# A change to a kernel

A Trainium2 kernel in raw Bass. Each change is traced through the code before it is run; then its result is given, and at the end why.

## The inputs

From the reference program:

~~~python
D_MODEL = 1024
BATCH = 1
SEQ = 256
DEPTH = 2
GRID_W = 64
CTX_LEN = 256
RET_HEADS = 4
RET_QK_HEAD = 128
RET_V_HEAD = 256
RET_QK_WIDTH = RET_HEADS * RET_QK_HEAD
RET_V_WIDTH = RET_HEADS * RET_V_HEAD
CONV_WIDTH = 1024
CONV_TAPS = 3
D_FF = 2816
CHUNK = 128
N_MOD = 9
ROPE_BASE = 10000.0
NORM_EPS = 1e-6
IN_SECTIONS = (RET_QK_WIDTH, RET_V_WIDTH, RET_QK_WIDTH, RET_V_WIDTH, CONV_WIDTH, CONV_WIDTH, CONV_WIDTH, D_MODEL, D_MODEL)
IN_WIDTH = 2 * RET_QK_WIDTH + 2 * RET_V_WIDTH + 3 * CONV_WIDTH + 2 * D_MODEL
KV_WIDTH = RET_QK_WIDTH + RET_V_WIDTH
kernel_name = "hybrid_retention_shortconv_macaron_dit"
_drawn_inputs = setup_inputs
def setup_inputs(seed: int = 0) -> dict:
    key = jax.random.key(seed)
    ks = jax.random.split(key, 20)
    def nrm(k, shape, scale=1.0):
        return jax.random.normal(k, shape, jnp.float32) * scale
    base_decay = jnp.log1p(-jnp.power(2.0, -5.0 - jnp.arange(RET_HEADS, dtype=jnp.float32)))
    return {
        "x": nrm(ks[0], (BATCH, SEQ, D_MODEL)),
        "c": nrm(ks[1], (BATCH, D_MODEL)),
        "ctx": nrm(ks[2], (BATCH, CTX_LEN, D_MODEL)),
        "c_ctx": nrm(ks[3], (D_MODEL,)),
        "norm_w": 1.0 + nrm(ks[4], (DEPTH, 3, D_MODEL), 0.05),
        "w_mod": nrm(ks[5], (DEPTH, D_MODEL, N_MOD * D_MODEL), 0.3 * D_MODEL ** -0.5),
        "b_mod": nrm(ks[6], (DEPTH, N_MOD * D_MODEL), 0.02),
        "ffn1_w_up": nrm(ks[7], (DEPTH, D_MODEL, 2 * D_FF), D_MODEL ** -0.5),
        "ffn1_w_down": nrm(ks[8], (DEPTH, D_FF, D_MODEL), D_FF ** -0.5),
        "w_in": nrm(ks[9], (DEPTH, D_MODEL, IN_WIDTH), D_MODEL ** -0.5),
        "ret_log_decay": base_decay[None, None, :] * (1.0 + nrm(ks[10], (DEPTH, 2, RET_HEADS), 0.05)),
        "conv_w": nrm(ks[11], (DEPTH, CONV_TAPS, CONV_WIDTH), CONV_TAPS ** -0.5),
        "w_ret_out": nrm(ks[12], (DEPTH, RET_V_WIDTH, D_MODEL), RET_V_WIDTH ** -0.5),
        "w_conv_out": nrm(ks[13], (DEPTH, CONV_WIDTH, D_MODEL), CONV_WIDTH ** -0.5),
        "w_out": nrm(ks[14], (DEPTH, D_MODEL, D_MODEL), D_MODEL ** -0.5),
        "ffn2_w_up": nrm(ks[15], (DEPTH, D_MODEL, 2 * D_FF), D_MODEL ** -0.5),
        "ffn2_w_down": nrm(ks[16], (DEPTH, D_FF, D_MODEL), D_FF ** -0.5),
        "final_norm_w": 1.0 + nrm(ks[17], (D_MODEL,), 0.05),
    }
def setup_inputs(seed=0):
    import zlib
    import numpy as np
    out = dict(_drawn_inputs(seed))
    spreads = {}
    factors = {'c_ctx': 3.007, 'norm_w': 2.982}
    for name, (base, spread) in spreads.items():
        noise = np.random.default_rng([zlib.crc32(name.encode()), seed]).standard_normal(out[name].shape)
        drawn = base * np.exp(spread * noise) if base else spread * noise
        out[name] = __import__('jax').numpy.asarray(drawn.astype(out[name].dtype))
    for name, factor in factors.items():
        out[name] = (out[name] * factor).astype(out[name].dtype)
    return out
~~~

## The kernel

This version passes the check below. Parts that the changes do not touch are left out, as marked.

~~~python
import math
from contextlib import ExitStack
import numpy as np
import concourse.bass as bass
from concourse import mybir
F32 = mybir.dt.float32
F32R = mybir.dt.float32r
ACT = mybir.ActivationFunctionType
ALU = mybir.AluOpType
AXX = mybir.AxisListType.X
P = 128
D = 1024
KT = D // P
NX = 256
NC = 256
DEPTH = 2
# ... lines 17 to 59 left out
HALF = 256
# ... lines 61 to 64 left out
        self.bank, self.use = bank, use
class Stage:
    def __init__(self, kind, layer, T, which=0):
        self.kind, self.layer, self.T, self.which = kind, layer, T, which
        self.segs = T // NX
        self.cols = slice(0, T)
        self.split = 0
# ... lines 72 to 81 left out
    def acc(self, bank):
        self.uses[bank] += 1
        return Acc(bank, self.uses[bank])
# ... lines 85 to 100 left out
def plan():
    p = Plan()
    def stage(kind, layer, T, units, operands=0, which=0):
# ... lines 104 to 108 left out
        if s.wide and kind in ("up", "q", "g", "conv", "gates"):
# ... lines 110 to 121 left out
    for layer in range(DEPTH):
        last = layer == DEPTH - 1
# ... lines 124 to 163 left out
    for at, s in enumerate(p.stages):
        after = p.stages[at + 1] if at + 1 < len(p.stages) else None
# ... lines 166 to 172 left out
        elif s.kind in ("up", "k"):
# ... lines 174 to 182 left out
        elif s.kind == "ret":
# ... lines 184 to 205 left out
            after.acc.append(p.acc(1 if small else 0))
            s.hs[3] = p.acc(3)
        elif s.kind == "g":
            for c in range(s.early, s.n):
                s.acc.append(p.acc(c if s.wide else c % 4))
        elif s.kind in ("conv", "gates"):
            s.acc = []
            for c in range(s.n):
                totals(s.u + c, 1)
                s.acc.append(p.acc(c % (8 if s.wide and s.kind == "conv" else 4)))
        elif s.rows:
            if s.kind == "out":
                s.ht = [p.acc(4 + i) for i in range(4)]
            s.acc = [p.acc(4 + i) for i in range(4)]
            if s.kind == "down":
                s.rest_acc = p.acc(0)
            if s.kind == "out":
                after.halves = [p.hn, p.hn + 1]
                p.hn += 2
        elif s.kind in ("down", "out"):
# ... lines 226 to 232 stand in the diff
                    if c == 0:
                        s.acc.append(p.acc(n % 4))
            totals(s.u + (KT - s.split) * pt, s.split * pt)
            order = [(n, None) for n in range(KT - s.split)]
            for h in range(2):
                order += [(n, h) for n in range(KT - s.split, KT)]
# ... lines 239 to 250 stand in the diff
    user, uses = {}, {}
    for s in p.stages:
        rows = s.layer == DEPTH - 1 and s.T == NX
        for c in range(s.n):
            u = s.u + c
            slot = (u + (rows and s.kind in ("up", "down"))) % SLOTS
            if s.kind in ("v", "g"):
# ... lines 258 to 262 left out
            elif rows and s.kind == "down" and JF - 8 <= c < JF - 4:
# ... lines 264 to 268 left out
def build(nc, x, c, ctx_in, c_ctx, norm_w, w_mod, b_mod, up1, down1, w_in, log_decay, conv_w,
# ... lines 270 to 282 left out
    Y = place("Y", [P, KT, 2, 512], F32R)
    zone = cursor[0]
    cursor[0] += 98304
    Z = place("Z", [P, JF, 2, 512], F32R, zone)
# ... lines 287 to 302 left out
    M = place("M", [P, KT, 2, 512], F32R, zone + 65536)
    PARTS = place("PARTS", [P, 2, 2, 512], F32, zone + 90112)
# ... lines 305 to 313 left out
    S = place("S", [P, JF, 2, 512], F32, zone)
# ... lines 315 to 320 left out
    SQACC = place("SQACC", [P, 512])
    RB = place("RB", [P, 512])
    CV = place("CV", [P, 512])
# ... lines 324 to 328 left out
    ONES = place("ONES", [P, P])
# ... lines 330 to 341 left out
    with es:
        B = [es.enter_context(nc.psum_tensor(f"bank{i}", [P, 512], F32)) for i in range(8)]
        def sem(name):
            return es.enter_context(nc.semaphore(name))
        raw_landed = [sem(f"raw_landed{s}") for s in range(SLOTS + 5)]
        mod_landed = [sem(f"mod_landed{s}") for s in range(2)]
        drained = [sem(f"drained{b}") for b in range(8)]
        wm_landed = [sem(f"wm_landed{b}") for b in range(16)]
        c_landed, vec_landed, keep_landed, lg_landed, mixc_landed = (
            sem("c_landed"), sem("vec_landed"), sem("keep_landed"), sem("lg_landed"), sem("mixc_landed"))
        x_landed = [sem("x_landed"), sem("ctx_landed")]
        gate_done, half_copied, taken = sem("gate_done"), sem("half_copied"), sem("taken")
        gates_set, gate_rows, final_landed = sem("gates_set"), sem("gate_rows"), sem("final_landed")
        ht_turned, row_done, xrow_done, xsq_done, ssb_done = (
            sem("ht_turned"), sem("row_done"), sem("xrow_done"), sem("xsq_done"), sem("ssb_done"))
# ... lines 357 to 364 stand in the diff
            sem("sq_done"), sem("sqsum_done"), sem("ss_done"), sem("rb_done"))
        y_done, yhi_done, ylo_done, amul_done, gate_set = (
            sem("y_done"), sem("yhi_done"), sem("ylo_done"), sem("amul_done"), sem("gate_set"))
        rot_landed = [sem("k_swapped"), sem("q_swapped")]
        rope_part, rope_done = sem("rope_part"), sem("rope_done")
        kq_hi, kq_lo = sem("kq_hi"), sem("kq_lo")
        v_hi, v_lo, p_hi, p_lo = sem("v_hi"), sem("v_lo"), sem("p_hi"), sem("p_lo")
        exp_done, dec_part, dec_done = sem("exp_done"), sem("dec_part"), sem("dec_done")
        score_done, ov_done, osq_done, osum_done, on_done = (
            sem("score_done"), sem("ov_done"), sem("osq_done"), sem("osum_done"), sem("on_done"))
        hss_done, hrb_done = sem("hss_done"), sem("hrb_done")
        half_row_done, half_scaled, half_base_done = (
            sem("half_row_done"), sem("half_scaled"), sem("half_base_done"))
        mod_step, mod_fin, mod_sum, mods_ready = (
            sem("mod_step"), sem("mod_fin"), sem("mod_sum"), sem("mods_ready"))
        small_set, vec_turned, x_turned = (
            sem("small_set"), sem("vec_turned"), sem("x_turned"))
        c_turned, sc_wide, wm_used, cols_done, mods0_done = (
            sem("c_turned"), sem("sc_wide"), sem("wm_used"), sem("cols_done"), sem("mods0_done"))
        x_summed, ctx_summed, x_rooted, x_inverse, diag_done, rb0_done = (
            sem("x_summed"), sem("ctx_summed"), sem("x_rooted"), sem("x_inverse"), sem("diag_done"), sem("rb0_done"))
        xn_done, full_done, y0_hi, y0_lo = (
            sem("xn_done"), sem("full_done"), sem("y0_hi"), sem("y0_lo"))
        left_done, right_done, out_stored = sem("left_done"), sem("right_done"), sem("out_stored")
# ... lines 389 to 423 left out
        HCOLS = (slice(0, HALF), slice(HALF, 2 * HALF))
        def drain_wait(eng, acc):
            eng.wait_ge(drained[acc.bank], acc.use)
        def bank_wait(eng, acc):
            if acc.use > 1:
                eng.wait_ge(drained[acc.bank], acc.use - 1)
        def prob(part, h, t):
            x, c = ((PXR, PCR), (PXH, PCH), (PXL, PCL))[part]
# ... lines 432 to 434 left out
        def unit_words(u):
            for s in stages:
                if s.u <= u < s.u + s.n:
                    short = s.kind == "down" and not s.rows and (u - s.u) % 3 == 2
                    return (JF - 2 * KT) * P if short else UW
            return UW
        def piece_index(sec, k):
            return KT * (sec - 2) + k
# ... lines 443 to 449 stand in the diff
                slot = pl.slot[u]
                if pl.prior[u] is not None:
                    sp.wait_ge(unit_done, pl.prior[u] + 1)
                dst = raw_weights(u)
                if slot < SLOTS:
                    dst = dst.rearrange("p (k n) -> p k n", k=src.shape[1])
# ... lines 456 to 543 left out
        def _(pe):
            mm = nc.tensor.matmul
# ... lines 546 to 550 left out
            def wide_unit(u, bank, X, cols, operands):
                pe.wait_ge(hi_done, u + 1)
# ... lines 553 to 556 left out
                pe.wait_ge(lo_done, u + 1)
                for k in range(KT):
                    ins = mm(bank[:, 0:HALF], wblock(u, 1, k), X[:, k, 0, cols], start=False, stop=(k == KT - 1))
                ins.then_inc(unit_done, 1)
            def mod_total(u):
                if u in pl.totals:
                    sec = pl.totals[u]
                    bank_wait(pe, pl.total_acc[sec])
                    pe.wait_ge(mod_fin, 8 * (sec - 1))
                    mm(B[5][:, 0:64], CK[:, CK_QS:CK_QS + P], MR[:], start=True, stop=True).then_inc(mod_sum, 1)
            def unit(s, cc, acc, X, k0=0, nk=KT, first=True, end=True, operands=None):
                u = s.u + cc
                mod_total(u)
                if first:
                    bank_wait(pe, acc)
                if s.wide:
                    return wide_unit(u, B[acc.bank], X, s.cols, operands)
                pe.wait_ge(lo_done, u + 1)
                for kk in range(nk):
                    if operands is not None:
                        pe.wait_ge(oplo_done, operands + k0 + kk + 1)
                    ins = block_mm(B[acc.bank][:, 0:s.T], u, kk, X, k0 + kk, s.cols,
                                   first and kk == 0, end and kk == nk - 1)
                ins.then_inc(unit_done, 1)
            def first_products(s, h, cols, k, units):
                y = KT * s.halves[h]
                pe.wait_ge(yhi_done, y + k + 1)
                for cc in units:
                    for part in range(2):
                        mm(B[cc][:, cols], wblock(s.u + cc, part, k), Y[:, k, 0, cols],
                           start=(k == 0 and part == 0), stop=False)
                pe.wait_ge(ylo_done, y + k + 1)
                for cc in units:
                    ins = mm(B[cc][:, cols], wblock(s.u + cc, 0, k), Y[:, k, 1, cols],
                             start=False, stop=(k == KT - 1))
# ... lines 592 to 598 stand in the diff
                pe.wait_ge(lo_done, s.u + 3)
# ... lines 600 to 613 stand in the diff
                into = halves2(B[bank][:])
                mm(into, X[:, k, 0, TCOLS[t]], w[0], start=(k == 0), stop=False)
                mm(into, X[:, k, 0, TCOLS[t]], w[1], start=False, stop=False)
                return mm(into, X[:, k, 1, TCOLS[t]], w[0], start=False, stop=(k == s.n - 1))
            def row_product_half(s, k, t, c, e, X, bank):
                w = [weights(s.u + k, part) for part in range(2)]
                w = [halves2(a[:, 512 * c:512 * c + 512]) if pl.slot[s.u + k] < SLOTS else a[:, c, :, :] for a in w]
                into = halves2(B[bank][:])[:, 0, :]
                mm(into, X[:, k, 0, TCOLS[t]], w[0][:, e, :], start=(e == 1 and k == s.n - 4), stop=False)
                mm(into, X[:, k, 0, TCOLS[t]], w[1][:, e, :], start=False, stop=False)
                return mm(into, X[:, k, 1, TCOLS[t]], w[0][:, e, :], start=False, stop=(k == s.n - 1))
            def last_bank(s, X, operands):
                row_product(s, s.n - 5, 1, 1, X, s.acc[3].bank).then_inc(unit_done, 1)
                bank_wait(pe, s.rest_acc)
                for e, acc in enumerate((s.acc[3], s.rest_acc)):
                    for k in range(s.n - 4, s.n):
                        ins = row_product_half(s, k, 1, 1, e, X, acc.bank)
                        if e == 1:
                            ins.then_inc(unit_done, 1)
                    if e == 0:
                        ins.then_inc(half_row_done, 1)
            def row_stage(s, X, operands, between=None):
                last = s.n - 5
                for k in range(last):
                    pe.wait_ge(lo_done, s.u + k + 1)
                    pe.wait_ge(oplo_done, operands + k + 1)
                    for i in range(4):
                        if k == 0:
                            bank_wait(pe, s.acc[i])
                        ins = row_product(s, k, i // 2, i % 2, X, s.acc[i].bank)
                    ins.then_inc(unit_done, 1)
                for i in range(4):
# ... lines 646 to 648 left out
                    for k in range(last, s.n):
                        if i == 0:
                            pe.wait_ge(lo_done, s.u + k + 1)
                            pe.wait_ge(oplo_done, operands + k + 1)
                        ins = row_product(s, k, i // 2, i % 2, X, s.acc[i].bank)
                        if i == 3:
                            ins.then_inc(unit_done, 1)
# ... lines 656 to 667 left out
            def row_units(s, t, between=None):
                if t == 0:
                    for cc in range(4):
                        bank_wait(pe, s.acc[cc])
                        pe.wait_ge(lo_done, s.u + cc + 1)
                for k in range(KT):
# ... lines 674 to 676 left out
                    for cc in range(4):
                        hi, lo = wblock(s.u + cc, 0, k), wblock(s.u + cc, 1, k)
                        if k:
                            mm(B[cc][:, TCOLS[t]], lo, Y[:, k, 0, TCOLS[t]], start=False, stop=False)
                        ins = mm(halves2(B[cc][:])[:, :, TCOLS[t]], hi, Y[:, k, :, TCOLS[t]],
                                 start=(k == 0), stop=(k == KT - 1))
                        if k == 0:
                            mm(B[cc][:, TCOLS[t]], lo, Y[:, k, 0, TCOLS[t]], start=False, stop=False)
                        if t == 1 and k == KT - 1:
                            ins.then_inc(unit_done, 1)
            def keep_clock(n, bank=6):
                for _ in range(n):
                    mm(B[bank][:, 0:P], ONES[:], ONES[:], start=True, stop=True)
            def sumsq(s, h):
# ... lines 691 to 700 stand in the diff
            ident = CK[:, CK_ID:CK_ID + P]
            pe.wait_ge(c_landed, 32)
            nc.tensor.transpose(B[6][:, 0:2 * KT], CROWS[:], ident[0:2 * KT, 0:2 * KT]).then_inc(c_turned, 1)
            keep_clock(6, 3)
            for s in stages:
                T = s.T
                if s.kind == "ada":
                    up_s = follows(s)
                    def modulation(b):
                        g, sec = b // 4, 1 - b % 4 // 2
                        acc = s.rows[g][sec]
                        if b % 2 == 0:
                            bank_wait(pe, acc)
                        pe.wait_ge(wm_landed[b], 16)
                        for kk in range(4):
                            ins = mm(B[acc.bank][32 * kk:32 * kk + 32, 0:GROUP], SCW[:, 4 * (b % 2) + kk, :],
                                     WM[b][:, kk, :], start=(b % 2 == 0), stop=(b % 2 == 1),
                                     tile_position=(0, 32 * kk))
                        ins.then_inc(wm_used, 1)
                    def columns(g, sec):
                        acc = s.cols_acc[g][sec]
                        bank_wait(pe, acc)
# ... lines 723 to 727 left out
                    def first_units(ks, units):
                        for cc in units:
                            if 0 in ks:
                                bank_wait(pe, up_s.acc[cc])
                                pe.wait_ge(lo_done, up_s.u + cc + 1)
                        for k in ks:
# ... lines 734 to 739 left out
                            for cc in units:
                                ins = mm(B[cc][:], HI[cc][:, k * P:(k + 1) * P], Y[:, k, 1, :],
                                         start=False, stop=(k == KT - 1))
                                if k == KT - 1:
                                    ins.then_inc(unit_done, 1)
                    for half in range(2):
                        pe.wait_ge(x_landed[half], 16)
                        for k in range(KT):
                            if half == 0:
                                bank_wait(pe, s.turn[k])
# ... lines 750 to 754 left out
                    bank_wait(pe, s.vec_acc)
# ... lines 756 to 765 left out
                    bank_wait(pe, s.rb_acc)
                    pe.wait_ge(diag_done, 4)
                    mm(B[6][:], ONES[:], DIAG[:], start=True, stop=True).then_inc(rb0_done, 1)
# ... lines 769 to 804 left out
                elif s.kind in ("up", "k"):
                    before = stages[stages.index(s) - 1]
# ... lines 807 to 833 left out
                elif s.kind == "ret":
# ... lines 835 to 842 left out
                    def scores(h):
                        for half in range(2):
                            acc = s.sc[h, half]
                            bank_wait(pe, acc)
# ... lines 847 to 850 left out
                        if not small:
                            bank_wait(pe, s.sc[h, 2])
# ... lines 853 to 856 left out
                    def outputs(h):
# ... lines 858 to 861 left out
                        for e in range(s.nO):
                            pe.wait_ge(p_lo, s.score + s.nP * h + 2 + e)
                            bank_wait(pe, s.pv[h, e])
# ... lines 865 to 874 left out
                    def head_sumsq(h):
                        pe.wait_ge(osum_done, s.hh + h + 1)
                        bank_wait(pe, s.hs[h])
# ... lines 878 to 898 left out
                elif s.kind == "gates":
                    for cc in range(s.n):
                        ready = {2: s.o - 2 * KT, 3: s.o - KT}.get(cc)
                        unit(s, cc, s.acc[cc], (Y, Y, R, C)[cc % 4], operands=ready)
                        if s.wide and cc in (8, 12, 16, 20):
                            i = cc // 4 - 2
                            a = follows(s).ht[i]
                            bank_wait(pe, a)
# ... lines 907 to 915 left out
                elif s.kind in ("down", "out"):
                    X, pt = (Z, 3) if s.kind == "down" else (M, 1)
                    nx = follows(s)
                    for n in range(KT - s.split):
                        for part in range(pt):
                            nk = min(KT, JF - KT * part)
                            ready = s.o - (JF if s.kind == "down" else KT) if n == 0 else None
                            unit(s, n * pt + part, s.acc[n], X, KT * part, nk, part == 0, part == pt - 1, ready)
                    tail = range(s.u + (KT - s.split) * pt, s.u + s.n)
# ... lines 925 to 934 stand in the diff
                            for kk in range(nk):
                                ins = block_mm(bank, u, kk, X, KT * part + kk, cols,
# ... lines 937 to 946 stand in the diff
            split_at = [0]
            def split_upto(u):
                while split_at[0] <= min(u, last_u - 1):
                    v = split_at[0]
                    split_at[0] += 1
                    act.wait_ge(raw_landed[pl.slot[v]], pl.landed[v])
                    A(weights(v, 0), raw_weights(v), ACT.Copy).then_inc(hi_done, 1)
# ... lines 954 to 957 left out
                        act.wait_ge(mod_step, 2 * (i - 1))
                    layer, within = sec // SECTIONS, sec % SECTIONS
                    act.dma_start(MODRAW[i % 2][:], w_mod[layer][k * P:(k + 1) * P, within * UW:(within + 1) * UW]
                                  ).then_inc(mod_landed[i % 2], 16)
            def step(u):
                split_upto(u + LEAD)
# ... lines 964 to 970 stand in the diff
                    dst = SQACC[:, cols]
                elif n == KT - 1:
                    dst = CV[:, cols]
                else:
                    if n > 2:
                        act.wait_ge(sqsum_done, s.add[n - 2, None])
                    dst = TMP[:, n % 2, cols]
                A(dst, H[:, n, cols], ACT.Square).then_inc(sq_done, 1)
            def root(s, h):
                cols, acc = HCOLS[h], s.ss_acc[h]
                act.wait_ge(ss_done, s.halves[h] + 1)
                A(RB[:, cols], B[4][:, 0:HALF], ACT.Sqrt, bias=EPST[:, 0:1], scale=1.0 / D).then_inc(drained[acc.bank], 1)
            def y_hi(s, h, ks):
                cols = HCOLS[h]
                which = 2 * s.which if s.kind == "up" else 1
                shift = MODS[:, SECTIONS * s.layer + 3 * which, h, :]
                for k in ks:
                    act.wait_ge(y_done, KT * s.halves[h] + k + 1)
                    A(Y[:, k, 0, cols], TMP[:, k % 4, cols], ACT.Identity, bias=shift[:, k:k + 1]).then_inc(yhi_done, 1)
            def upper_half(s, cc, dst):
                act.wait_ge(unit_done, s.u + cc + 1)
# ... lines 992 to 998 left out
            def row_square(r, t, c):
# ... lines 1000 to 1003 left out
                A(halves2(CV[:]), xrow(t, c), ACT.Square, accum_out=SS4[:, 2 * t + c:2 * t + c + 1]).then_inc(xsq_done, 1)
# ... lines 1005 to 1017 left out
            def y_rows(s, t, ks):
                for k in ks:
                    act.wait_ge(y_done, KT * s.halves[t] + k + 1)
                    A(Y[:, k, 0, TCOLS[t]], TMP[:, k % 4, 0:P], ACT.Copy).then_inc(yhi_done, 1)
# ... lines 1022 to 1033 left out
            def mix_load(s):
                if s.kind == "k":
                    act.wait_ge(unit_done, s.u)
# ... lines 1037 to 1050 left out
            A(SC[:].rearrange("p c k -> p (c k)"), B[6][:, 0:2 * KT], ACT.Silu).then_inc(drained[6], 1)
# ... lines 1052 to 1058 left out
            for s in stages:
# ... lines 1060 to 1099 left out
                elif s.kind == "up":
                    for cc in range(s.n):
# ... lines 1102 to 1115 left out
                        elif cc % 2 == 0:
                            act.wait_ge(unit_done, s.u + cc + 1)
                            if j > 1:
                                drain_wait(act, s.acc[2 * (j - 2) + 1])
                            A(TMP[:, o % 2, cols], B[s.acc[cc].bank][:, cols], ACT.Silu
                              ).then_inc(drained[s.acc[cc].bank], 1)
# ... lines 1122 to 1127 left out
                elif s.rows and s.kind == "out":
                    nx = follows(s)
# ... lines 1130 to 1147 left out
                elif s.rows:
# ... lines 1149 to 1151 left out
                    for t in range(2):
# ... lines 1153 to 1157 left out
                        else:
                            for e in range(2):
                                act.wait_ge(xrow_done, 8 + e)
                                act.wait_ge(xsq_done, 7 + e)
                                A(CV[:, 0:HALF], xrow(1, 1)[:, e, :], ACT.Square, accum_out=SSQ[:, e:e + 1]).then_inc(xsq_done, 1)
# ... lines 1163 to 1171 left out
                elif s.kind in ("down", "out"):
                    pt = 3 if s.kind == "down" else 1
                    nx = follows(s)
                    for n in range(KT - s.split):
                        for part in range(pt):
                            step(s.u + n * pt + part)
                        square(s, n, None, s.acc[n])
                    tail = KT - s.split
                    for u in range(s.u + tail * pt, s.u + s.n):
                        mod_loads(u)
# ... lines 1182 to 1195 stand in the diff
                    dst = KTT if s.kind == "k" else QTT
                    for cc in range(4):
                        step(s.u + cc)
                        if s.kind == "q" and cc == 1:
                            swapped(s.layer, 0, KTT, stages[stages.index(s) - 1].acc)
                        if s.wide:
                            upper_half(s, cc, TMP[:, cc, HALF:2 * HALF])
                            continue
                        act.wait_ge(unit_done, s.u + cc + 1)
                        A(dst[:, cc, cols], B[s.acc[cc].bank][:, cols], ACT.Copy, scale=scale
                          ).then_inc(drained[s.acc[cc].bank], 1)
                elif s.kind == "v":
# ... lines 1208 to 1210 left out
                    for cc in range(8):
# ... lines 1212 to 1226 left out
                        if cc % 4 == 3:
                            act.wait_ge(unit_done, s.u + cc + 1)
                            for tt in range(4):
                                b = s.acc[4 * (cc // 4) + tt].bank
                                A(VR[s.layer][cc // 4][:, :, tt, :], B[b][:].rearrange("p (a n) -> p a n", a=2), ACT.Copy
                                  ).then_inc(drained[b], 1)
                        if cc == 4:
                            value_hi(s, 0)
                elif s.kind == "ret":
                    def head_out(h):
                        for e in range(s.nO):
                            act.wait_ge(ov_done, s.ov + s.nO * h + e + 1)
                            A(O[:, 2 * h:2 * h + 2, e * NX:(e + 1) * NX],
                              B[s.pv[h, e].bank][:].rearrange("p (a b) -> p a b", a=2), ACT.Copy
                              ).then_inc(drained[s.pv[h, e].bank], 1)
# ... lines 1242 to 1247 left out
                    def head_root(h):
# ... lines 1249 to 1252 left out
                        A(RB[:, cols], B[b][:, cols], ACT.Sqrt, bias=EPST[:, 0:1], scale=1.0 / DV
                          ).then_inc(drained[b], 1)
# ... lines 1255 to 1325 left out
                elif s.kind == "gates":
                    for cc in range(s.n):
# ... lines 1328 to 1360 left out
                        elif role == 1:
                            act.wait_ge(unit_done, s.u + cc + 1)
                            if n:
                                act.wait_ge(prod_done, s.pr + n)
                            A(CV[:, cols], B[s.acc[cc].bank][:, cols], ACT.Sigmoid
                              ).then_inc(drained[s.acc[cc].bank], 1)
# ... lines 1367 to 1372 left out
        def _(dve):
# ... lines 1374 to 1376 left out
            def split_upto(u):
                while split_at[0] <= min(u, last_u - 1):
                    v = split_at[0]
                    split_at[0] += 1
                    dve.wait_ge(hi_done, v + 1)
                    V_.tensor_tensor(weights(v, 1), raw_weights(v), weights(v, 0).bitcast(F32), ALU.subtract).then_inc(lo_done, 1)
# ... lines 1383 to 1393 left out
            def mod_reduce(sec):
                dve.wait_ge(mod_step, 2 * KT * (sec - 1))
                for r in range(4):
# ... lines 1397 to 1401 left out
                    V_.tensor_reduce(MR[:, 16 * r:16 * r + 16], MT[:].rearrange("p (b k) -> p b k", k=32),
                                     AXX, ALU.add).then_inc(mod_fin, 1)
            def mod_store(sec):
# ... lines 1405 to 1414 left out
                ins.then_inc(drained[5], 1)
# ... lines 1416 to 1432 left out
            def add_square(s, n, h=None):
                cols = s.cols if h is None else HCOLS[h]
                dve.wait_ge(sq_done, s.sq[n, h])
                if s.add[n, h] > 1:
                    dve.wait_ge(sqsum_done, s.add[n, h] - 1)
                square = CV[:, cols] if n == KT - 1 else TMP[:, n % 2, cols]
                V_.tensor_tensor(SQACC[:, cols], SQACC[:, cols], square, ALU.add).then_inc(sqsum_done, 1)
            norm_count, gate_count = [0], [0]
            def norm_scale(s):
# ... lines 1442 to 1445 left out
                for cond in range(2):
                    V_.scalar_tensor_tensor(AMUL[:, cond, :], section(s.layer, 3 * which + 1)[:, cond, :], 1.0, w,
                                            ALU.add, ALU.mult).then_inc(amul_done, 1)
            def reciprocal(s, h):
                n = s.halves[h]
                drain_wait(dve, s.ss_acc[h])
# ... lines 1452 to 1458 stand in the diff
                def y_lo(k):
                    dve.wait_ge(yhi_done, y + k + 1)
                    V_.scalar_tensor_tensor(Y[:, k, 1, cols], TMP[:, k % 4, cols], shift[:, h, k:k + 1],
                                            Y[:, k, 0, cols].bitcast(F32), ALU.add, ALU.subtract).then_inc(ylo_done, 1)
                for k in range(KT):
                    if k >= 4:
                        dve.wait_ge(ylo_done, y + k - 3)
                    V_.scalar_tensor_tensor(TMP[:, k % 4, cols], H[:, k, cols], AMUL[:, h, k:k + 1], RB[:, cols],
# ... lines 1467 to 1472 stand in the diff
                mods_wait(SECTIONS * s.layer + sec)
                gate_count[0] += 1
                V_.tensor_scalar(GATE[:], section(s.layer, sec), factor, None, ALU.mult).then_inc(gate_set, 1)
                dve.wait_ge(gate_set, gate_count[0])
            def residual(s, n, acc, h=None, to=0):
                for cond in range(s.segs) if h is None else (h,):
                    cols = HCOLS[cond]
                    src = cols if h is None else HCOLS[to]
# ... lines 1481 to 1486 stand in the diff
                V_.tensor_copy(gate_row(r, c).rearrange("p a (b q) -> p a b q", b=2), rows[:, c, :, :, :]).then_inc(dense, 1)
            def row_residual(s, r, t, c):
                i = 2 * t + c
                acc, part = s.acc[i], PARTS[:, c, :, HALF:2 * HALF]
                if i < 3:
                    dve.wait_ge(row_done, 3 * r + i + 1)
                else:
                    dve.wait_ge(unit_done, s.u + s.n)
                V_.tensor_tensor(part, halves2(B[acc.bank][:]), gate_row(r, c), ALU.mult).then_inc(drained[acc.bank], 1)
                drain_wait(dve, acc)
                V_.tensor_tensor(xrow(t, c), part, xrow(t, c), ALU.add).then_inc(xrow_done, 1)
            def last_residual(s, e):
                part, x = PARTS[:, 1, :, HALF:2 * HALF], xrow(1, 1)
                if e == 0:
                    dve.wait_ge(half_row_done, 1)
                    V_.tensor_tensor(part, halves2(B[s.acc[3].bank][:]), gate_row(1, 1), ALU.mult).then_inc(half_scaled, 1)
                    dve.wait_ge(half_scaled, 1)
                    V_.tensor_tensor(x, part, x, ALU.add).then_inc(xrow_done, 1)
                else:
                    dve.wait_ge(xrow_done, 8)
                    dve.wait_ge(unit_done, s.u + s.n)
# ... lines 1508 to 1510 left out
                    V_.tensor_tensor(x[:, 1, :], part[:, 1, :], x[:, 1, :], ALU.add).then_inc(xrow_done, 1)
            def row_inverse(r, t):
                dve.wait_ge(xroot_done, 2 * r + t + 1)
                V_.reciprocal(RT4[:, t:t + 1], RT4[:, t:t + 1]).then_inc(xinv_done, 1)
            def xn_rows(t):
# ... lines 1516 to 1518 left out
                V_.tensor_scalar(halves2(SQACC[:]), xrow(t, 0), RT4[:, t:t + 1], None, ALU.mult).then_inc(xn_left, 1)
# ... lines 1520 to 1539 left out
            def merge(s, cc, src, dst=None):
                dve.wait_ge(half_copied, s.hc + cc + 1)
                acc = s.acc[cc]
                V_.tensor_tensor(src if dst is None else dst, B[acc.bank][:, 0:HALF], src, ALU.add
                                 ).then_inc(drained[acc.bank], 1)
# ... lines 1545 to 1553 left out
            V_.memset(ONES[:], 1.0).then_inc(small_set, 1)
# ... lines 1555 to 1560 left out
            for s in stages:
                T, cols = s.T, s.cols
                if s.kind == "ada":
                    def mods0(g, sec):
# ... lines 1565 to 1569 left out
                        V_.tensor_tensor(MODS[:, sec, :, 2 * g:2 * g + 2],
                                         B[acc.bank][:, 0:4].rearrange("p (m c) -> p c m", c=2),
                                         both(VT[:, at:at + 2]), ALU.add).then_inc(drained[acc.bank], 1)
# ... lines 1573 to 1645 left out
                elif s.kind == "up":
                    for cc in range(s.n):
# ... lines 1648 to 1659 left out
                        elif cc % 2 == 1:
                            if cc > 1:
                                operand_lo(s, o - 1, Z)
                            dve.wait_ge(unit_done, u + 1)
                            drain_wait(dve, s.acc[cc - 1])
                            V_.tensor_tensor(TMP[:, 2 + o % 2, cols], B[s.acc[cc].bank][:, cols], TMP[:, o % 2, cols],
                                             ALU.mult).then_inc(drained[s.acc[cc].bank], 1)
                        mod_work(u)
                    operand_lo(s, s.o + JF - 1, Z)
                elif s.rows and s.kind == "out":
                    nx = follows(s)
# ... lines 1671 to 1709 left out
                elif s.kind in ("down", "out"):
                    pt = 3 if s.kind == "down" else 1
                    nx = follows(s)
                    set_gate(s)
                    for n in range(KT - s.split):
                        for part in range(pt):
                            step(s.u + n * pt + part)
                            if part < pt - 1:
                                mod_work(s.u + n * pt + part)
                        dve.wait_ge(unit_done, s.u + (n + 1) * pt)
                        residual(s, n, s.acc[n]).then_inc(drained[s.acc[n].bank], 1)
                        if 0 < n < KT - 1:
                            add_square(s, n)
                        mod_work(s.u + n * pt + pt - 1)
                    tail = KT - s.split
                    for u in range(s.u + tail * pt, s.u + s.n):
# ... lines 1726 to 1744 stand in the diff
                        if s.wide:
                            merge(s, cc, TMP[:, cc, HALF:2 * HALF], QTT[:, cc, cols])
                        mod_work(s.u + cc)
                elif s.kind == "v":
                    def heads2(ap):
                        return ap.rearrange("p (a n) -> p a n", a=1).broadcast_to([P, 2, NX])
                    cos, sin = heads2(CM[:, CM_COS:CM_COS + NX]), heads2(CM[:, CM_SIN:CM_SIN + NX])
                    at = stages.index(s)
                    dve.wait_ge(mixc_landed, 16 * (s.layer + 1))
                    for cc in range(8):
                        step(s.u + cc)
                        if cc < 4:
# ... lines 1757 to 1773 left out
                            V_.tensor_tensor(src, a, b, ALU.add).then_inc(rope_done, 1)
# ... lines 1775 to 1780 left out
                        if 2 <= cc < 6:
# ... lines 1782 to 1788 left out
                            V_.tensor_tensor(DEC[:, h, 0:2, :].rearrange("p a n -> p (a n)"), G4[:, 0, :], G4[:, 1, :],
                                             ALU.add).then_inc(dec_done, 1)
                            dve.wait_ge(exp_done, e + 4)
                            V_.tensor_tensor(DEC[:, h, 2:4, :].rearrange("p a n -> p (a n)"), G4[:, 2, :], G4[:, 3, :],
                                             ALU.add).then_inc(dec_done, 1)
                        if cc == 6:
                            value_lo(s, 0)
                elif s.kind == "ret":
                    nP, nO = s.nP, s.nO
                    dve.wait_ge(dec_done, 2 * HEADS * (s.layer + 1))
                    def probs(h):
                        if h >= 2:
                            dve.wait_ge(ov_done, s.ov + nO * (h - 1))
                        for t in range(nP):
# ... lines 1803 to 1806 left out
                            V_.tensor_tensor(dst, B[bank][:].rearrange("p (a n) -> p a n", a=2), d, ALU.mult
                                             ).then_inc(drained[bank], 1)
# ... lines 1809 to 1813 left out
                    def head_norm(h):
                        drain_wait(dve, s.hs[h])
                        V_.reciprocal(RB[:, cols], RB[:, cols]).then_inc(hrb_done, 1)
# ... lines 1817 to 1820 left out
                    def head_sum(h):
                        dve.wait_ge(osq_done, s.hh + h + 1)
                        t = TMP[:, 2 * (h % 2), cols]
                        V_.tensor_tensor(t, t, TMP[:, 2 * (h % 2) + 1, cols], ALU.add).then_inc(osum_done, 1)
# ... lines 1825 to 1976 left out
def kernel(**inputs):
# ... lines 1978 to 1982 left out
    for name in _INS + ["keep", "mix"]:
        a = np.ascontiguousarray(inputs[name] if name in inputs else tables[name])
        arrays[f"in_{name}_dram"] = a
        args.append(nc.dram_tensor(f"in_{name}_dram", a.shape, mybir.dt.from_np(a.dtype), kind="ExternalInput").ap())
    args.append(nc.dram_tensor("out_0_dram", (1, NX, D), F32, kind="ExternalOutput").ap())
# ... lines 1988 to 1990 left out
~~~

## The check

Each version is built for the chip and then run in the instruction-level simulator with its race detector on. The run must end, and the outputs must be finite and agree with the reference within bounds. A version can fail by a data race, a semaphore race, a deadlock, NaN or inf, wrong values, a read of memory that it has not written, or a refusal by the build. The simulator fills memory that was never written with NaN and refuses most reads of bytes that still belong to an earlier tile.

## Change 1, to the kernel above

~~~diff
--- before.py
+++ after.py
@@ -226,7 +226,6 @@
             pt = 3 if s.kind == "down" else 1
             s.split = 1 if s.kind == "down" else 2
             s.acc, s.sq, s.add = [], {}, {}
-            last = KT if s.split == 1 else KT - 1
             for n in range(KT - s.split):
                 for c in range(pt):
                     totals(s.u + n * pt + c, 1)
@@ -239,12 +238,14 @@
             for n, h in order:
                 p.sq += 1
                 s.sq[n, h] = p.sq
-                if 0 < n < last:
+                if n:
                     p.add += 1
                     s.add[n, h] = p.add
-            p.splits += 1
             s.splits = p.splits
-            s.half_acc = [p.acc(7), p.acc(6)]
+            p.splits += s.split
+            s.half_acc = [[p.acc(7)], [p.acc(6)] * s.split]
+            if s.split == 2:
+                s.half_acc[0].append(p.acc(3))
             after.halves = [p.hn, p.hn + 1]
             p.hn += 2
             after.ss_acc = [p.acc(4) for _ in after.halves]
@@ -357,8 +358,8 @@
         xroot_done, xinv_done, xn_left, xn_right, xn_turned, scaled, dense = (
             sem("xroot_done"), sem("xinv_done"), sem("xn_left"), sem("xn_right"), sem("xn_turned"), sem("scaled"),
             sem("dense"))
-        hi_done, lo_done, unit_done, half_done = (
-            sem("hi_done"), sem("lo_done"), sem("unit_done"), sem("half_done"))
+        hi_done, lo_done, unit_done, half_done, tail_added = (
+            sem("hi_done"), sem("lo_done"), sem("unit_done"), sem("half_done"), sem("tail_added"))
         prod_done, ophi_done, oplo_done, mix_done = (
             sem("prod_done"), sem("ophi_done"), sem("oplo_done"), sem("mix_done"))
         sq_done, sqsum_done, ss_done, rb_done = (
@@ -443,7 +444,7 @@
         def follows(s):
             return stages[stages.index(s) + 1]
         def last_add(s, h):
-            return s.add[KT - s.split, h]
+            return s.add[KT - 1, h]
         @block.sync
         def _(sp):
             def load(u, src):
@@ -592,7 +593,7 @@
                     if h == 1 and k == KT - 1:
                         ins.then_inc(unit_done, 1)
             def first_four(s, after_out, between):
-                for cc in range(4):
+                for cc in range(4 if after_out else 3):
                     mod_total(s.u + cc)
                 for cc in range(3):
                     bank_wait(pe, s.acc[cc])
@@ -600,14 +601,19 @@
                 for h, cols in enumerate(HCOLS):
                     for k in range(KT):
                         first_products(s, h, cols, k, range(3))
-                        if h == 0 and k == (KT - 1 if after_out else 5):
+                        if h == 0 and k == (5 if after_out else 2):
                             between()
+                    if not after_out:
+                        continue
                     if h == 0:
                         bank_wait(pe, s.acc[3])
                         pe.wait_ge(lo_done, s.u + 4)
                     for k in range(KT):
                         ins = block_mm(B[3][:, cols], s.u + 3, k, Y, k, cols, k == 0, k == KT - 1)
-                ins.then_inc(unit_done, 1)
+                if after_out:
+                    ins.then_inc(unit_done, 1)
+                else:
+                    unit(s, 3, s.acc[3], Y)
             def row_product(s, k, t, c, X, bank):
                 w = [weights(s.u + k, part) for part in range(2)]
                 w = [halves2(a[:, 512 * c:512 * c + 512]) if pl.slot[s.u + k] < SLOTS else a[:, c, :, :] for a in w]
@@ -691,10 +697,7 @@
                 bank_wait(pe, follows(s).ss_acc[h])
                 pe.wait_ge(sqsum_done, last_add(s, h))
                 cols = HCOLS[h]
-                if s.split == 2:
-                    pe.wait_ge(sq_done, s.sq[KT - 1, h])
-                    mm(B[4][:, 0:HALF], ONES[:], CV[:, cols], start=True, stop=False)
-                mm(B[4][:, 0:HALF], ONES[:], SQACC[:, cols], start=(s.split == 1), stop=True).then_inc(ss_done, 1)
+                mm(B[4][:, 0:HALF], ONES[:], SQACC[:, cols], start=True, stop=True).then_inc(ss_done, 1)
             pe.wait_ge(small_set, 1)
             keep_clock(16, 3)
             pe.wait_ge(keep_landed, 16)
@@ -925,10 +928,11 @@
                     for u in tail:
                         mod_total(u)
                     for h, cols in enumerate(HCOLS):
-                        bank_wait(pe, s.half_acc[h])
                         for i, u in enumerate(tail):
                             part, to = i % pt, i // pt
-                            bank = B[s.half_acc[h].bank][:, to * HALF:(to + 1) * HALF]
+                            if part == 0 and (h == 0 or to == 0):
+                                bank_wait(pe, s.half_acc[h][to])
+                            bank = B[s.half_acc[h][to].bank][:, HCOLS[h * to]]
                             nk = min(KT, JF - KT * part)
                             if h == 0:
                                 pe.wait_ge(lo_done, u + 1)
@@ -937,10 +941,10 @@
                                                part == 0 and kk == 0, part == pt - 1 and kk == nk - 1)
                                 if h == 1 and kk == nk - 1:
                                     ins.then_inc(unit_done, 1)
-                                if h == 1 and i == 0 and kk == (6 if s.kind == "down" else 5):
+                                if h == 1 and i == 0 and kk == 4:
                                     sumsq(s, 0)
-                        if h == 0:
-                            ins.then_inc(half_done, 1)
+                            if h == 0 and part == pt - 1:
+                                ins.then_inc(half_done, 1)
         @block.scalar
         def _(act):
             A = nc.scalar.activation
@@ -964,7 +968,10 @@
                 mod_loads(u)
             def square(s, n, h, acc):
                 cols = s.cols if h is None else HCOLS[h]
-                drain_wait(act, acc)
+                if h == 1 and n < KT - 1:
+                    act.wait_ge(tail_added, 1)
+                else:
+                    drain_wait(act, acc)
                 if n == 0:
                     if follows(s).halves[0]:
                         act.wait_ge(ss_done, follows(s).halves[0])
@@ -1182,14 +1189,17 @@
                     split_upto(nx.u + 2)
                     A(RT4[:, 3:4], EPST[:, 0:1], ACT.Sqrt)
                     for n in range(tail, KT):
-                        square(s, n, 0, s.half_acc[0])
+                        square(s, n, 0, s.half_acc[0][n - tail])
+                    if s.kind == "out":
+                        split_upto(nx.u + 3)
                     root(nx, 0)
-                    y_hi(nx, 0, range(KT))
+                    y_hi(nx, 0, range(6))
                     for n in range(tail, KT):
-                        square(s, n, 1, s.half_acc[1])
-                    split_upto(nx.u + 3)
+                        square(s, n, 1, s.half_acc[1][n - tail])
+                    y_hi(nx, 0, range(6, KT))
                     mix_load(nx)
                     root(nx, 1)
+                    split_upto(nx.u + 3)
                     y_hi(nx, 1, range(KT))
                 elif s.kind == "k" or s.kind == "q":
                     scale = DK ** -0.5 if s.kind == "k" else 1.0
@@ -1452,7 +1462,7 @@
                 V_.reciprocal(RB[:, HCOLS[h]], RB[:, HCOLS[h]]).then_inc(rb_done, 1)
                 dve.wait_ge(rb_done, n + 1)
                 dve.wait_ge(amul_done, 2 * norm_count[0])
-            def norm(s, h):
+            def norm(s, h, before=None):
                 which = 2 * s.which if s.kind == "up" else 1
                 shift = section(s.layer, 3 * which)
                 cols, y = HCOLS[h], KT * s.halves[h]
@@ -1467,6 +1477,13 @@
                                             ALU.mult, ALU.mult).then_inc(y_done, 1)
                     if k:
                         y_lo(k - 1)
+                    if before is not None and k == 5:
+                        for n in range(KT - before.split, KT):
+                            tail_residual(before, n, 1)
+                    elif before is not None and k > 5:
+                        n = k if before.split == 2 else KT - 1
+                        if k == 6 or before.split == 2:
+                            add_square(before, n, 1)
                 y_lo(KT - 1)
             def set_gate(s):
                 sec, factor = (5, 1.0) if s.kind == "out" else (6 * s.which + 2, 0.5)
@@ -1481,6 +1498,18 @@
                     ins = V_.scalar_tensor_tensor(H[:, n, cols], B[acc.bank][:, src], GATE[:, cond, n:n + 1],
                                                   H[:, n, cols], ALU.mult, ALU.add)
                 return ins
+            def tail_residual(s, n, h):
+                to, pt = n - (KT - s.split), s.n // KT
+                if h == 0:
+                    dve.wait_ge(half_done, s.splits + to + 1)
+                else:
+                    dve.wait_ge(unit_done, s.u + (n + 1) * pt)
+                acc = s.half_acc[h][to]
+                ins = residual(s, n, acc, h, h * to)
+                if h == 0 or n == KT - 1:
+                    ins.then_inc(drained[acc.bank], 1)
+                else:
+                    ins.then_inc(tail_added, 1)
             def gate_row_dense(r, c):
                 dve.wait_ge(gate_rows, 32 + 16 * 7)
                 rows = MODACC[:, r, :].rearrange("p (q c a b) -> p c a b q", c=2, a=2, b=2)
@@ -1726,19 +1755,15 @@
                         mod_work(u)
                     split_upto(nx.u + 2)
                     norm_scale(nx)
-                    for h in range(2):
-                        if h == 0:
-                            dve.wait_ge(half_done, s.splits)
-                        else:
-                            dve.wait_ge(unit_done, s.u + s.n)
-                        for to in range(s.split):
-                            ins = residual(s, tail + to, s.half_acc[h], h, to)
-                        ins.then_inc(drained[s.half_acc[h].bank], 1)
-                        add_square(s, tail, h)
-                        if h == 1:
-                            split_upto(nx.u + 3)
-                        reciprocal(nx, h)
-                        norm(nx, h)
+                    for n in range(tail, KT):
+                        tail_residual(s, n, 0)
+                        add_square(s, n, 0)
+                    if s.kind == "out":
+                        split_upto(nx.u + 3)
+                    reciprocal(nx, 0)
+                    norm(nx, 0, s)
+                    reciprocal(nx, 1)
+                    norm(nx, 1)
                 elif s.kind == "k" or s.kind == "q":
                     for cc in range(4):
                         step(s.u + cc)
~~~

### Trace

1. The diff in order.
- Plan: `last` goes and the add counter runs for every n > 0. `s.splits` is read before `p.splits += s.split`. `half_acc` becomes lists: `[[p.acc(7)], [p.acc(6)] * s.split]`, plus `p.acc(3)` for an "out" stage.
- A semaphore `tail_added` is new. `last_add` returns `s.add[KT - 1, h]`.
- `first_four`: `between()` moves to k = 5 or 2. When the stage does not follow "out", unit 3 runs through `unit`.
- `sumsq` no longer reads CV.
- The PE tail waits per bank, `half_done` counts per tile, and `sumsq(s, 0)` sits at kk = 4.
- ACT: `square` waits on `tail_added` for h = 1, n < 7. `split_upto(nx.u + 3)` and `y_hi` are reordered.
- DVE: `norm` gains `before`, and `tail_residual` replaces the tail loop, so the second half's residuals and square sums run inside `norm(nx, 0, s)`.

2. Counters. For "out", split = 2 and n = 6, 7; for "down", split = 1 and n = 7. `order` ends 6/h0, 7/h0, 6/h1, 7/h1. ACT issues its squares in that order. DVE adds 6 and 7 for h0, then at k = 6 adds 6 and at k = 7 adds 7 for h1. "down" adds n = 7 once, at k = 6. Each `sqsum_done` wait of `s.add - 1` therefore matches. `last_add` now names n = 7, which exists in both cases.

3. `half_done`. PE increments for h = 0 at each `part == pt - 1`: two for "out", one for "down". DVE waits `s.splits + to + 1`, with splits advanced by `s.split`. Starting from 0, "out" waits 1 then 2. `pt = s.n // KT` gives 1 for 8 units and 3 for 24. The counts agree.

4. Does bank 3 collide with `s.acc[3]`, or with the next stage's bank 3? `p.acc(3)` is taken after n = 3 took it, so `bank_wait(pe, s.half_acc[0][1])` waits for that drain. The next user waits for the drain made by `ins.then_inc(drained[acc.bank], 1)` when h == 0. Bank 7 works alike. Bank 6 is one Acc listed twice and drained once, at n = KT - 1, so its count is right too.

5. Can the three engines deadlock inside `norm(nx, 0, s)`? DVE at k = 5 has issued y for 0..5 and `y_lo(4)`, and needs only PE's `unit_done` for the tail. PE's `sumsq(s, 0)` at kk = 4 waits for adds that DVE made before `reciprocal`, so PE goes on. ACT does `y_hi` 0..5, then the squares on `tail_added` and the drain, then `y_hi` 6, 7. DVE at k = 6 needs yhi of 5 for `y_lo(5)`, already possible, then square 6. At k = 7, `y_lo(6)` needs yhi of 6, which ACT reaches after squares 6 and 7. Both residuals precede k = 6, so no cycle forms. `tail_added` is waited at 1, which is enough if only one non-row "out" stage exists: the last layer's "out" takes the `s.rows` branch, leaving layer 0.

6. Can the earlier `split_upto(nx.u + 3)` for "out" wait on a tail unit? Line 443's neighbours load after `unit_done >= prior + 1`. SLOTS is left out. If a slot recurs SLOTS units later, the passing "down" split of `nx.u + 2` = u + 26 before tail units u + 21..23 end needs a prior of at most u + 20, that is SLOTS of at least 6. "out" then asks for u + 11 - 6 = u + 5, before its tail at u + 6. No hang follows on that reading. For "down", DVE drops its explicit split of `nx.u + 3`, and `step` in the next stage supplies it before PE's `unit(s, 3, ...)` can pass `lo_done`.

7. SBUF overlaps. ACT's square for n = 6, h = 1 writes `TMP[:, 0, HCOLS[1]]`, while `norm(nx, 0)` uses `TMP[:, k % 4, HCOLS[0]]`: disjoint columns. n = 7 goes to CV with the same column split. The h1 residual writes `H[:, n, HCOLS[1]]` while the norm reads HCOLS[0]. GATE is set once before, and `norm_scale` writes AMUL only. These close. In `norm(nx, 1)`, the TMP columns written by the h1 square are ordered behind `sq_done`, the add, `ss_done` and `rb_done`.

8. PSUM in the second half of "out". PE writes `B[s.half_acc[h][to].bank][:, HCOLS[h * to]]`. h = 1, to = 0 is bank 6, columns 0:256; h = 1, to = 1 is bank 6, columns 256:512. The wait is skipped for the second: `if part == 0 and (h == 0 or to == 0)`. Unit u + 6 increments `unit_done` at its last kk, and PE proceeds to unit u + 7's products into the same bank with no wait in between, because `lo_done` is waited only for h == 0.

9. Who reads bank 6 meanwhile? The removed DVE code waited `unit_done >= s.u + s.n` = u + 8 before touching either tile. Now `tail_residual(s, 6, 1)` waits `s.u + (n + 1) * pt` = u + 7 and then `residual` reads `B[6][:, 0:256]`. That permits DVE reading bank 6 on all quadrants while PE writes columns 256:512 of bank 6.

10. Does something else order the two? DVE reaches this read after `reciprocal(nx, 0)`, which depends on `ss_done` from `sumsq(s, 0)`. That sits at kk = 4 of tile 0, ahead of tile 1's matmuls in PE's queue. Then come six scalings and five `y_lo` on DVE and `y_hi` on ACT, none of which waits for unit u + 7. The delay of those vector instructions may usually let PE finish (about 33 products of 256 columns remain), but that is time, not a semaphore. Only n = 7's later wait for u + 8 covers tile 1, after the n = 6 read.

11. The Trainium skill's PSUM page states that TensorE writing and VectorE reading one bank and quadrant collide even on disjoint columns, and that guards must be by bank and quadrant. Different columns therefore do not close this. The h = 0 tiles do not meet it, since they lie in banks 7 and 3. "down" has a single tile and is not exposed.

12. Forecast: counters, slots and waits hold together and values should be right. The one fault is the read of bank 6 at `unit_done` u + 7 beside PE's unordered writes to the other half of bank 6, a PSUM bank conflict. It would be reported on ordering, though a detector that looks only at actual overlap or exact bytes could miss it, which leaves some chance of a pass.

Verdict before the run: it fails with a data race (chance of passing: 35 in 100).

### Result

The version failed with a data race.

~~~text
PsumBankConflict: PSUM bank conflict (core 0): DVE READ(bank6) and the earlier PE WRITE(bank6) both use PSUM bank 6, partitions 0-31, and nothing orders them: the earlier instruction is PE instruction #4270 and engine DVE is only synchronized with PE instructions through #4246.
Prior Instruction I-5889 :  PE Matmult out=[dt.float32@bank6_set+256:[[512, 128], [1, 256]]] in=[dt.float32r@M_72_set+7424:[[8192, 128], [1, 256]], dt.float32r@LO5_120_set+896:[[1024, 128], [1, 128]]] start_tensor_calc=False stop_tensor_calc=True tile_size=(128, 128) tile_position=(0, 0)  update:S[unit_done]++1
Current Instruction I-17689 : DVE TensorScalarPtr wait:S[unit_done]>=155 out=[dt.float32@H_49_set+3328:[[4096, 128], [1, 256]]] in=[dt.float32@bank6_set:[[512, 128], [1, 256]], dt.float32@GATE_140_set+14:[[16, 128], [1, 1]], dt.float32@H_49_set+3328:[[4096, 128], [1, 256]]] op0=AluOpType.mult reverse0=False op1=AluOpType.add reverse1=False apply_transpose=False is_tensor_scalar_addr=False is_scalar_tensor_tensor=True is_tensor_tensor_scan=False negate_second_output=False  update:S[tail_added]++1
~~~

## Trying a fix

Steps 8 to 10 found it: DVE's wait at 155 is `s.u + 7`, covering PE #4246; #4247 to #4270 are unit `s.u + 7`'s 24 products into `bank6_set+256`. The n = 6 read needs 156, `s.u + s.n`, which n = 7 awaits next anyway, without another bank.

~~~diff
--- before.py
+++ after.py
@@ -1500,9 +1500,9 @@
                 return ins
             def tail_residual(s, n, h):
-                to, pt = n - (KT - s.split), s.n // KT
+                to = n - (KT - s.split)
                 if h == 0:
                     dve.wait_ge(half_done, s.splits + to + 1)
                 else:
-                    dve.wait_ge(unit_done, s.u + (n + 1) * pt)
+                    dve.wait_ge(unit_done, s.u + s.n)
                 acc = s.half_acc[h][to]
                 ins = residual(s, n, acc, h, h * to)
~~~

The first read of bank 6 now follows every PE write of both tiles. PE reaches 156 without waiting for the k = 5 residuals: `sumsq(s, 0)` needs only first-half adds, finished before `reciprocal`, so no cycle forms. "down" keeps its count of 24 units. No count or space changes. The remaining risk is a fault hidden behind this one, likely in the earlier `split_upto(nx.u + 3)` or the reordered square sums. Chance of passing: 87 in 100.

The patched version passed the check.

The run confirms the wait at `s.u + s.n`; the patched version was not run on a chip. The patch cures the fault. It gives up the overlap of the n = 6 residual with unit `s.u + 7`; a bank of its own for the second tile in `s.half_acc`, with its own drain count, was not tried. "`sumsq(s, 0)` needs only first-half adds" is false: it also waits on `follows(s).ss_acc[h]`. "No count" is too: this wait's rises by one.

## Why change 1 failed

The Trainium skill's PSUM page decides: a TensorE write and a VectorE read in one bank and quadrant collide even on disjoint columns. By that page, such an overlap on the chip raises `PSUM_COLLISION`, and the colliding read mostly gets wrong data (chip not run). Before the change, DVE waited for `s.u + s.n` before it read either tile of the second half.

The trace in hindsight. The trace's forecast was right. Step 9 decided it, with steps 8, 10 and 11, which hold. The 33 remaining products recount as 9 + 24.

Step 6 rested on the left-out SLOTS and on the left-out DVE `step`. Step 3's "Starting from 0" was an assumed start for `s.splits`, not a printed one. Step 12's doubt, that a detector "could miss it", is settled: the message names the pair by bank, on disjoint columns. The patched version keeps the new counters, `tail_added` and the moved splits, so the check finds no fault in them.

To carry over. When a wait for a whole group is split into waits per tile, check whether the tiles share a PSUM bank. If they do, a semaphore must order each read against every TensorE write in that bank and quadrant, even when the columns are disjoint; here the first read waits for the last write.
